# A change to a kernel

A Trainium2 kernel in raw Bass. Each change is traced through the code before it is run; then its result is given, and at the end why.

## The inputs

From the reference program:

~~~python
D_MODEL = 1024
BATCH = 1
SEQ = 512
DEPTH = 1
DEC_BATCH = 8
DEC_SEQ = 4
PAST_LEN = 2048
PAGE_SIZE = 128
D_MIX = D_MODEL
D_HGRN = D_MIX // 2
H_HGRN = 4
DK_HGRN = D_HGRN // H_HGRN
DV_HGRN = D_HGRN // H_HGRN
D_FOX = D_MIX - D_HGRN
H_FOX = 8
DH_FOX = D_FOX // H_FOX
D_FF = 2816
CHUNK_HGRN = 64
Q_BLOCK = 128
EPS = 1e-6
TINY = 1e-30
NEG = -1e30
D_IN = 4 * D_HGRN + 3 * D_FOX + H_FOX
kernel_name = 'hymba_hgrn2_fox_macaron_step'
_drawn_inputs = setup_inputs
def setup_inputs(seed: int = 0) -> dict:
    key = jax.random.key(seed)
    ks = jax.random.split(key, 24)
    n_pages = PAST_LEN // PAGE_SIZE
    n_used = DEC_BATCH * n_pages
    n_pool = n_used + max(1, n_used // 4)
    nrm = jax.random.normal
    f32 = jnp.float32
    page_table = jax.random.permutation(ks[0], n_pool)[:n_used].reshape(DEC_BATCH, n_pages).astype(jnp.int32)
    return {
        'x_prompt': nrm(ks[1], (BATCH, SEQ, D_MODEL), f32),
        'x_sample': nrm(ks[2], (DEC_BATCH, DEC_SEQ, D_MODEL), f32),
        'cache_k': nrm(ks[3], (DEPTH, n_pool, PAGE_SIZE, H_FOX, DH_FOX), f32),
        'cache_v': nrm(ks[4], (DEPTH, n_pool, PAGE_SIZE, H_FOX, DH_FOX), f32),
        'cache_logf': jax.nn.log_sigmoid(3.0 + nrm(ks[5], (DEPTH, n_pool, PAGE_SIZE, H_FOX), f32)),
        'state_hgrn': 0.5 * nrm(ks[6], (DEPTH, DEC_BATCH, H_HGRN, DK_HGRN, DV_HGRN), f32),
        'page_table': page_table,
        'norm_ffn1': 1.0 + 0.02 * nrm(ks[7], (DEPTH, D_MODEL), f32),
        'ffn1_w_in': nrm(ks[8], (DEPTH, D_MODEL, 2 * D_FF), f32) * D_MODEL ** -0.5,
        'ffn1_w_out': nrm(ks[9], (DEPTH, D_FF, D_MODEL), f32) * D_FF ** -0.5,
        'norm_mix': 1.0 + 0.02 * nrm(ks[10], (DEPTH, D_MODEL), f32),
        'w_in_mix': nrm(ks[11], (DEPTH, D_MODEL, D_IN), f32) * D_MODEL ** -0.5,
        'hgrn_lb': nrm(ks[12], (DEPTH, D_HGRN), f32),
        'fox_f_bias': 3.0 + 0.5 * nrm(ks[13], (DEPTH, H_FOX), f32),
        'hgrn_out_gain': 1.0 + 0.02 * nrm(ks[14], (DEPTH, D_HGRN), f32),
        'fox_out_gain': 1.0 + 0.02 * nrm(ks[15], (DEPTH, D_FOX), f32),
        'w_out_mix': nrm(ks[16], (DEPTH, D_MIX, D_MODEL), f32) * D_MIX ** -0.5,
        'norm_ffn2': 1.0 + 0.02 * nrm(ks[17], (DEPTH, D_MODEL), f32),
        'ffn2_w_in': nrm(ks[18], (DEPTH, D_MODEL, 2 * D_FF), f32) * D_MODEL ** -0.5,
        'ffn2_w_out': nrm(ks[19], (DEPTH, D_FF, D_MODEL), f32) * D_FF ** -0.5,
        'norm_final': 1.0 + 0.02 * nrm(ks[20], (D_MODEL,), f32),
    }
def setup_inputs(seed=0):
    import zlib
    import numpy as np
    out = dict(_drawn_inputs(seed))
    spreads = {}
    factors = {'norm_ffn1': 4.959,
     'hgrn_out_gain': 8.0,
     'fox_out_gain': 5.144,
     'norm_ffn2': 8.0,
     'norm_final': 2.963}
    for name, (base, spread) in spreads.items():
        noise = np.random.default_rng([zlib.crc32(name.encode()), seed]).standard_normal(out[name].shape)
        drawn = base * np.exp(spread * noise) if base else spread * noise
        out[name] = __import__('jax').numpy.asarray(drawn.astype(out[name].dtype))
    for name, factor in factors.items():
        out[name] = (out[name] * factor).astype(out[name].dtype)
    return out
~~~

## The kernel

This version passes the check below. Parts that the changes do not touch are left out, as marked.

~~~python
from contextlib import ExitStack
import numpy as np
import concourse.bass as bass
from concourse import mybir
F32 = mybir.dt.float32
F32R = mybir.dt.float32r
I32 = mybir.dt.int32
U8 = mybir.dt.uint8
ACT = mybir.ActivationFunctionType
ALU = mybir.AluOpType
AX_X = mybir.AxisListType.X
ds = bass.ds
P = 128
# ... lines 14 to 17 left out
SEQ = 512
DB, DS_ = 8, 4
NS = DB * DS_
T = SEQ + NS
HALF = T // 2
TT = SEQ // P
D_FF = 2816
KD = D // P
KF = D_FF // P
CHUNKS = (12, 10)
H_HG, H_FX, DH = 4, 8, 64
# ... lines 29 to 33 left out
UC = 2 * P
SLOT = max(CHUNKS) * UC
SCALE = DH ** -0.5
assert sum(CHUNKS) == KF and all(c % 2 == 0 for c in CHUNKS) and SEQ % P == 0
def build(nc, io):
    y_prompt, y_sample, k_prompt, v_prompt, lf_prompt, s_prompt, k_sample, v_sample, lf_sample, s_sample = io["outs"]
    ctx = ExitStack()
    with ctx:
        ROW = 4 * T
        X0 = (nc.sbuf_base + 63) // 64 * 64
        Z0 = X0 + KD * ROW
        T0 = Z0 + 2 * KD * ROW + 2 * CHUNKS[0] * ROW
# ... lines 46 to 48 left out
        def at(name, shape, dt, offset):
            size = int(np.prod(shape[1:])) * (1 if dt == U8 else 4)
            assert offset + size <= END, (name, offset + size, END)
            return nc.alloc_sbuf_tensor_at(name, shape, dt, offset=offset)
# ... lines 53 to 57 left out
        xT = at("xT", [P, KD, T], F32, X0)
        n_hi = [at("n1_hi", [P, KD, T], F32R, Z0), at("n2_hi", [P, KD, T], F32R, Z0 + 2 * CHUNKS[0] * ROW)]
        n_lo = [at("n1_lo", [P, KD, T], F32R, Z0 + KD * ROW),
# ... lines 61 to 64 left out
        pT = at("mix_projT", [P, MIX_TILES, T], F32, Z0 + 2 * KD * ROW)
        o_hi = at("mix_out_hi", [P, KD, T], F32R, Z0)
        o_lo = at("mix_out_lo", [P, KD, T], F32R, Z0 + KD * ROW)
        x_nat = at("x_nat", [P, TT + 1, D], F32, Z0 + 2 * KD * ROW)
        x_gained = at("x_gained", [P, KD, T], F32, Z0 + (2 * CHUNKS[0] + KD) * ROW)
        y_nat = at("y_nat", [P, TT + 1, D], F32, RING)
        a_n = at("ffn_a", [P, 2, HALF], F32, T0)
# ... lines 72 to 77 stand in the diff
        RSTD_AT = top[0]
        rstd = const("rstd", [P, 2, HALF])
        SUMSQ_AT = top[0]
        sumsq = const("sumsq", [P, T])
        SQ_AT = top[0]
        sq = const("sq", [P, T])
        MS_AT = top[0]
        ms = const("mean_sq", [P, T])
# ... lines 86 to 91 stand in the diff
        wf = const("w_forget", [P, KD, H_FX])
        wf_hi = const("w_forget_hi", [P, KD, H_FX], F32R)
        wf_lo = const("w_forget_lo", [P, KD, H_FX], F32R)
        ffT = const("forgetT", [H_FX, T])
        ps = ctx.enter_context(nc.psum_tensor("ps", [P, 8, 512], F32))
        def sem(name):
# ... lines 98 to 104 stand in the diff
        w_landed = [sem("w_landed0"), sem("w_landed1")]
        w_hi_ready = sem("w_hi_ready")
        w_lo_ready = sem("w_lo_ready")
# ... lines 108 to 114 stand in the diff
        a_ready = sem("a_ready")
        silu_done = sem("silu_done")
        gated_ready = sem("gated_ready")
        ghi_ready = sem("ghi_ready")
        g_ready = sem("g_ready")
        sq_done = sem("sq_done")
        sq_added = sem("sq_added")
        sumsq_ready = sem("sumsq_ready")
        ss_done = sem("ss_done")
        ms_ready = sem("ms_ready")
        root_ready = sem("root_ready")
        rstd_step = sem("rstd_step")
# ... lines 127 to 130 left out
        yt_done = [sem("yt_done0"), sem("yt_done1")]
        y_copied = [sem("y_copied0"), sem("y_copied1")]
# ... lines 133 to 135 left out
        IN_B, OUT_B = CHUNKS[1] // 2, KD // 4
        P_MIX_IN = IN_A + OUT_A + IN_B + OUT_B
# ... lines 138 to 144 stand in the diff
        Y_ROWS = [slice(0, P)] * TT + [slice(P - NS, P)]
        def halves(t):
            return t.rearrange("p (s c) -> p s c", s=2)
        def bank(b, n=HALF):
            return ps[:, b, 0:n]
        def unit_psum(j, t):
            return ps[:, 4 * j + 2 * t:4 * j + 2 * t + 2, 0:HALF]
        SS = unit_psum(1, 1)
        block = ctx.enter_context(nc.Block())
        T_Q, T_F, T_I, T_G, T_FQ, T_FK, T_FV = (4 * n for n in range(7))
# ... lines 155 to 157 left out
        NJ = D_FX // P
# ... lines 159 to 190 left out
        def mix_prologue_scalar(act):
            act.wait_ge(lb_step, 1)
            nc.scalar.activation(lb[:, :], lb[:, :], ACT.Exp).then_inc(lb_step, 1)
        def mix_prologue(dve):
# ... lines 195 to 205 left out
            dve.wait_ge(gains_landed, 16 * N_CONST_LOADS)
            nc.vector.tensor_tensor(lb[:, :], hg_lb[:, :], hg_lb[:, :], ALU.subtract).then_inc(lb_step, 1)
            dve.wait_ge(lb_step, 2)
            nc.vector.reciprocal(one_lb[:, :], lb[:, :]).then_inc(lb_step, 1)
# ... lines 210 to 212 left out
            nc.vector.tensor_tensor(lb[:, :], lb[:, :], lb[:, :], ALU.subtract).then_inc(lb_step, 1)
            dve.wait_ge(lb_step, 5)
            nc.vector.tensor_scalar(one_lb[:, :], lb[:, :], -1.0, 1.0, ALU.mult, ALU.add).then_inc(lb_step, 1)
        def make_mix_consts(pool):
# ... lines 217 to 227 left out
            nc.gpsimd.memset(fx_reset[:, SEQ:T:DS_], 0.0).then_inc(const_done, 1)
# ... lines 229 to 265 left out
        UNIT_TILES = ((0, 1), (2,), (3,))
# ... lines 267 to 270 left out
        B_KT, B_S, B_O, B_M, B_L, B_C, B_D = 0, 2, 3, 4, 5, 6, 7
        M_NEW, M_CUM, M_LF, M_PT, M_PTN, M_MAX, M_TOP, M_SUM, M_OUT = 0, 0, 64, 0, 256, 0, 0, 0, 0
        NR = DS_ * H_FX
# ... lines 274 to 445 left out
        def later_pages_tensor(pe):
            pe.wait_ge(lf_scan, H_FX + 1)
            pe.wait_ge(mix_consts, 1)
            pe.matmul(LATER, d_later[:, :], d_tot[:, :], start=True, stop=True, skip_group_check=True).then_inc(tot_done, 1)
# ... lines 450 to 480 left out
        def value_pair(sp, w, pages):
            b, half, k = VALUE_PAIRS[w]
            dst, landed, _ = value_slot(w)
# ... lines 484 to 496 left out
        def mix_sync(sp):
# ... lines 498 to 508 left out
            for x in range(TURNS):
# ... lines 510 to 513 left out
                if x == 4:
                    sp.wait_ge(lf_copied, 1)
                    sp.dma_start(lf_prompt[0, 0].rearrange("(i p) h -> p i h", p=P), lf_nat[:, 0:TT, :],
                                 allow_slow_non_contiguous=True).then_inc(lf_stored, 16)
# ... lines 518 to 637 left out
        def states_tensor(pe, x):
# ... lines 639 to 710 left out
            if 0 <= c < 2 * TT + 1:
# ... lines 712 to 715 left out
                src, i = (T_FK, c) if c < TT + 1 else (T_FV, c - TT - 1)
# ... lines 717 to 937 left out
                    act.wait_ge(h_pe.sem, h_pe.after("kt", i))
# ... lines 939 to 964 left out
                act.wait_ge(s_pe.sem, s_pe.after("kt"))
# ... lines 966 to 974 left out
                act.wait_ge(s_dve.sem, s_dve.after("ms"))
# ... lines 976 to 1053 left out
        def decode_scalar(act, x):
            b, i = divmod(x, 8)
            def query(b):
# ... lines 1057 to 1059 left out
                for p in range(2):
                    half = slice(p * DH, (p + 1) * DH)
                    dst = d_q[b % 2][half, :].rearrange("k (j c) -> k j c", j=NJ)[:, :, p:p + NR:H_FX]
                    nc.scalar.activation(dst, pT[half, T_FQ:T_FQ + NJ, SEQ + b * DS_:SEQ + (b + 1) * DS_], ACT.Copy,
                                         scale=SCALE).then_inc(dq_done, 1)
# ... lines 1065 to 1246 left out
                    dve.wait_ge(h_act.sem, h_act.after("root", i))
# ... lines 1248 to 1325 left out
                dve.wait_ge(s_act.sem, s_act.after("sq"))
                nc.vector.tensor_scalar(s_ms[:, :], s_ss[:, :], 1.0 / P, EPS, ALU.mult, ALU.add).then_inc(s_dve.sem, 1)
            if x == 26:
                dve.wait_ge(s_act.sem, s_act.after("root"))
# ... lines 1330 to 1444 left out
        def decode_vector(dve, x):
# ... lines 1446 to 1466 left out
            if i == 5 and 1 <= b <= DB:
                dve.wait_ge(lsB_done, b)
                nc.vector.reciprocal(d_ls[:, 4:5], ps[:, B_M, M_SUM:M_SUM + 1]).then_inc(w_step, 1)
# ... lines 1470 to 1472 left out
                for half in range(2):
                    src = slice(half * 2 * NR, (half + 1) * 2 * NR)
                    dst = slice((1 - half) * 2 * NR, (2 - half) * 2 * NR)
# ... lines 1476 to 1478 left out
            for c in range(DB):
                if x == OUT_AT[c]:
                    dve.wait_ge(oT_done, c + 1)
                    for p in range(2):
                        half = slice(p * DH, (p + 1) * DH)
                        src = ps[half, B_M, M_OUT:M_OUT + P].rearrange("d (j t a q) -> d j t a q", j=NJ, t=DS_, q=2)
# ... lines 1485 to 1488 left out
        def sums_vector(dve, x):
            b, i = divmod(x, 8)
            if i == 4 and 1 <= b <= DB:
# ... lines 1492 to 1495 left out
                nc.vector.tensor_tensor(d_ls[:, 2:3], d_ls[:, 0:1], d_ls[:, 1:2], ALU.add).then_inc(ls_step, 1)
# ... lines 1497 to 1499 left out
        def mix_vector(dve, split_lo):
# ... lines 1501 to 1536 left out
            nc.vector.tensor_scalar(flat_m, ps[:, B_L, 0:NJ * NS], 1.0 / DH, EPS, ALU.mult, ALU.add).then_inc(fs_v, 1)
# ... lines 1538 to 1611 left out
        def mix_gpsimd(pool):
            pool.wait_ge(ff_done, 1)
            nc.gpsimd.memset(d_vn[:, :], 0.0).then_inc(dvn_zero, 1)
            for x in range(TURNS):
# ... lines 1616 to 1633 left out
                for h in range(H_FX):
                    if x == (FOX_AT - 4 if h < 2 else unit_at(3 * (h - 2) + 2) + 1):
# ... lines 1636 to 1638 left out
                        picked = ident[0:H_FX, h:h + 1].to_broadcast([H_FX, SEQ])
                        nc.gpsimd.tensor_copy(k_aug[h % 2][AUG_Q, :], picked).then_inc(head_rows, 1)
# ... lines 1641 to 1657 stand in the diff
                    sp.dma_start(t[:, :], io[name][0].rearrange("(h p) -> p h", p=P),
                                 allow_slow_non_contiguous=True).then_inc(gains_landed, 16)
                sp.dma_start(page_ids[:, :], io["page_table"].rearrange("b (g o) -> (b g) o", o=1)).then_inc(gains_landed, 16)
                sp.dma_start(page_row[:, :], io["page_table"].rearrange("(o b) g -> o (b g)", o=1)).then_inc(gains_landed, 16)
                sp.dma_start(f_bias[:, :], io["fox_f_bias"][0].rearrange("(h o) -> h o", o=1)).then_inc(gains_landed, 16)
            def slot_free(pair, j, first=False):
                if not first:
                    sp.wait_ge(w_lo_ready, 2 * pair + j - 1)
            def load_gate_up(pair, tile, j, w, first=False):
# ... lines 1667 to 1672 stand in the diff
                slot_free(pair, j)
                dst = w_raw[j][:, 0:kt * UC].rearrange("p (k c) -> p k c", c=UC)
                src = w[0, k0 * P:(k0 + kt) * P, :].rearrange("(k p) n -> p k n", p=P)
                h = kt // 2
                sp.dma_start(dst[:, 0:h, :], src[:, 0:h, ds(unit * UC, UC)]).then_inc(w_landed[j], 16)
                sp.dma_start(dst[:, h:kt, :], src[:, h:kt, ds(unit * UC, UC)]).then_inc(w_landed[j], 16)
            def ffn_loads(p0, w_in, w_out, first):
# ... lines 1680 to 1708 left out
            for i in range(TT + 1):
                dst = y_prompt[0, i * P:(i + 1) * P, :] if i < TT else y_sample.rearrange("b t d -> (b t) d")
                for q in range(2):
                    half = slice(q * 512, (q + 1) * 512)
                    sp.wait_ge(y_copied[q], i + 1)
                    sp.dma_start(dst[:, half], y_nat[Y_ROWS[i], i, half]).then_inc(y_stored, 16)
# ... lines 1715 to 1717 left out
        def _(pe):
            pe.wait_ge(const_ready, 2)
            for i in range(TT + 1):
# ... lines 1721 to 1750 stand in the diff
                if drained_units:
                    pe.wait_ge(drained, drained_units)
                for s in range(2):
                    mm = pe.matmul(SS[:, s, :], ones[:, :], sumsq[:, s * HALF:(s + 1) * HALF], start=True, stop=True)
# ... lines 1755 to 1768 stand in the diff
                    if c == 0:
                        first_pair(p0, stage, n_hi[f], n_lo[f])
                    with pe.Fori(1 if c == 0 else 0, pairs) as i:
                        for j in range(2):
                            unit(i + p0, j, KD, n_hi[f], n_lo[f])
# ... lines 1774 to 1781 stand in the diff
                    p0 += KD // 4
            ffn(0, P_FFN[0], 0)
            first_pair(P_MIX_IN, 1, n_hi[0], n_lo[0])
            with pe.Fori(1, MIX_PAIRS) as i:
                for j in range(2):
                    unit(i + P_MIX_IN, j, KD, n_hi[0], n_lo[0])
            pe.wait_ge(wf_split, 2)
            pe.wait_ge(drained, 2 * P_MIX_OUT - 1)
# ... lines 1790 to 1817 left out
            mm.then_inc(ss_done, 1)
# ... lines 1819 to 1823 left out
            pe.wait_ge(ms_ready, 4)
# ... lines 1825 to 1829 left out
        def _(act):
            def split_hi(pair, j, kt, first=False):
                act.wait_ge(w_landed[j], pair * 32 + 32)
# ... lines 1833 to 1849 stand in the diff
                split_hi(pair + 1, j, next_kt)
                act.wait_ge(a_ready, q + 1)
                nc.scalar.activation(a_silu[:, :, :], a_n[:, :, :], ACT.Silu).then_inc(silu_done, 1)
                act.wait_ge(gated_ready, q + 1)
                nc.scalar.activation(halves(g_hi[f][:, ds(tile, 1), :].rearrange("p o t -> p (o t)")), g_f[:, :, :],
                                     ACT.Copy).then_inc(ghi_ready, 1)
            def ffn(f, p0, stage):
                q0 = f * KF
                for c, (kt, pairs) in enumerate(zip(CHUNKS, (IN_A, IN_B))):
# ... lines 1859 to 1870 left out
                    for i in range(KD // 4):
                        for j in range(2):
                            last = i == KD // 4 - 1
# ... lines 1874 to 1876 left out
                            else:
                                act.wait_ge(mm_done, 2 * (p0 + i) + j + 1)
                            if c == 1 and f == 0:
                                next_input(stage + 1, 2 * (2 * i + j))
                            if end:
                                two = range(4 * i + 2 * j, 4 * i + 2 * j + 2)
                                for d in two:
                                    act.wait_ge(x_ready, 2 * KD + d + 1)
                                    square(1, d)
                                for d in two:
                                    if d < KD - 1:
                                        nc.scalar.activation(x_gained[:, d, :], xT[:, d, :], ACT.Copy,
                                                             scale=gains[:, 3, d:d + 1]).then_inc(xg_ready, 1)
                    p0 += KD // 4
            def next_input(stage, d0):
                f = 0 if stage < 2 else 1
                for d in range(d0, d0 + 2):
# ... lines 1894 to 1905 stand in the diff
            ffn(0, P_FFN[0], 0)
            root_mean_square(2)
            with act.Fori(0, MIX_PAIRS - 1 - H_HG // 2) as i:
                for j in range(2):
                    split_hi(i + (P_MIX_IN + 1), j, KD)
# ... lines 1911 to 1917 left out
            mix_scalar(act, split_hi)
            for i in range(KD // 4):
                for j in range(2):
                    split_hi(P_MIX_OUT + i + 1, j, KD)
                    next_input(2, 2 * (2 * i + j))
# ... lines 1923 to 1929 stand in the diff
                                     scale=y_rstd[Y_ROWS[i], i:i + 1]).then_inc(y_copied[0], 1)
        @block.vector
        def _(dve):
            def split_lo(pair, j, kt):
                dve.wait_ge(w_hi_ready, 2 * pair + j + 1)
                nc.vector.tensor_tensor(w_lo[j][:, 0:kt * UC], w_raw[j][:, 0:kt * UC],
# ... lines 1936 to 1944 stand in the diff
                if d == 0:
                    return
# ... lines 1947 to 1949 left out
                nc.vector.tensor_tensor(sumsq[:, :], x_sq[f][:, 0, :] if d == 1 else sumsq[:, :], x_sq[f][:, d, :],
                                        ALU.add).then_inc(sq_summed, 1)
                if d == KD - 1:
                    dve.wait_ge(sq_summed, (f + 1) * (KD - 1))
                    dve.sem_inc(sumsq_ready, 1)
# ... lines 1955 to 1971 stand in the diff
                    mean_squares(stage)
                nc.vector.tensor_tensor(a_n[:, :, :], unit_psum(j, 0), rstd[:, :, :], ALU.mult).then_inc(a_ready, 1)
                nc.vector.tensor_tensor(b_n[:, :, :], unit_psum(j, 1), rstd[:, :, :], ALU.mult).then_inc(drained, 1)
                split_lo(pair + 1, j, next_kt)
                dve.wait_ge(silu_done, q + 1)
                dve.wait_ge(drained, 2 * pair + j + 1)
# ... lines 1978 to 1981 left out
                nc.vector.tensor_tensor(lo, g_f[:, :, :], hi.bitcast(F32), ALU.subtract).then_inc(g_ready, 1)
            def add_out(pair, j, i, weight, last, x_tiles=0):
                dve.wait_ge(mm_done, 2 * pair + j + 1)
                for t in range(2):
                    x = halves(xT[:, 4 * i + 2 * j + t, :])
                    op = nc.vector.scalar_tensor_tensor(x, unit_psum(j, t), weight, x, ALU.mult, ALU.add)
                    if last:
                        op.then_inc(x_ready, 1)
                if last:
                    dve.wait_ge(x_ready, x_tiles + 2)
# ... lines 1992 to 1994 left out
            def ffn(f, p0, stage):
                q0 = f * KF
                for c, (kt, pairs) in enumerate(zip(CHUNKS, (IN_A, IN_B))):
# ... lines 1998 to 2004 left out
                    for j in range(2):
                        tile = 2 * (pairs - 1) + j
                        gate_step(p0 + pairs - 1, j, q0 + tile, f, tile, kt)
                    p0 += pairs
                    q0 += kt
                    if f == 0 and c == 1:
                        page_sums_vector(dve)
                    for i in range(KD // 4):
# ... lines 2013 to 2040 stand in the diff
                                    ALU.subtract).then_inc(wf_split, 1)
            ffn(0, P_FFN[0], 0)
            def project_out(pair, j, tile):
                dve.wait_ge(mm_done, 2 * pair + j + 1)
                for t in range(2):
                    out = pT[:, ds(tile + t, 1), :].rearrange("p o t -> p (o t)")
                    op = nc.vector.tensor_tensor(halves(out), unit_psum(j, t), rstd[:, :, :], ALU.mult)
                op.then_inc(drained, 1)
            for j in range(2):
                if j == 0:
                    dve.wait_ge(mm_done, 2 * P_MIX_IN + 1)
# ... lines 2052 to 2063 left out
            project_out(P_MIX_OUT - 1, 1, MIX_TILES - 2)
            dve.wait_ge(ff_done, 1)
            nc.vector.tensor_tensor(halves(ffT[:, :]), ps[0:H_FX, 2:4, 0:HALF], rstd[0:H_FX, :, :],
                                    ALU.mult).then_inc(ff_ready, 1)
            mix_vector(dve, split_lo)
            split_lo(P_MIX_OUT, 1, KD)
# ... lines 2070 to 2094 stand in the diff
                                        y_rstd[Y_ROWS[i], i:i + 1], None, ALU.mult).then_inc(y_copied[1], 1)
        @block.gpsimd
        def _(pool):
            nc.gpsimd.memset(ones[:, :], 1.0).then_inc(const_ready, 1)
            pool.wait_ge(const_ready, 1)
# ... lines 2100 to 2124 stand in the diff
_OUTS = [(1, SEQ, D), (DB, DS_, D), (1, 1, SEQ, H_FX, DH), (1, 1, SEQ, H_FX, DH), (1, 1, SEQ, H_FX),
         (1, 1, H_HG, P, P), (1, DB, DS_, H_FX, DH), (1, DB, DS_, H_FX, DH), (1, DB, DS_, H_FX), (1, DB, H_HG, P, P)]
def kernel(**inputs):
# ... lines 2128 to 2130 left out
    arrays, io = {}, {}
    for name in _INS:
        a = np.ascontiguousarray(inputs[name])
        arrays[f"in_{name}"] = a
        io[name] = nc.dram_tensor(f"in_{name}", a.shape, mybir.dt.from_np(a.dtype), kind="ExternalInput").ap()
    io["outs"] = [nc.dram_tensor(f"out_{i}", s, F32, kind="ExternalOutput").ap() for i, s in enumerate(_OUTS)]
# ... lines 2137 to 2139 left out
~~~

## The check

Each version is built for the chip and then run in the instruction-level simulator with its race detector on. The run must end, and the outputs must be finite and agree with the reference within bounds. A version can fail by a data race, a semaphore race, a deadlock, NaN or inf, wrong values, a read of memory that it has not written, or a refusal by the build. The simulator fills memory that was never written with NaN and refuses most reads of bytes that still belong to an earlier tile.

## Change 1, to the kernel above

~~~diff
--- before.py
+++ after.py
@@ -72,6 +72,9 @@
         b_n = at("ffn_b", [P, 2, HALF], F32, T0 + ROW)
         a_silu = at("ffn_a_silu", [P, 2, HALF], F32, T0 + 2 * ROW)
         g_f = at("ffn_gated", [P, 2, HALF], F32, T0 + 3 * ROW)
+        gain_rows = at("gain_rows", [4 * KD, P], F32, T0)
+        sq_b = [[at(f"x_sq1_{n}", [P, T], F32, Z0 + (26 + n % 2 + 12 * (n // 2)) * ROW) for n in range(4)],
+                [at(f"x_sq2_{n}", [P, T], F32, Z0 + (16 + n) * ROW) for n in range(4)]]
         w_raw = [at(f"w_raw{s}", [P, SLOT], F32, RING + s * 4 * SLOT) for s in range(2)]
         w_hi = [at(f"w_hi{s}", [P, SLOT], F32R, RING + (2 + s) * 4 * SLOT) for s in range(2)]
         w_lo = [at(f"w_lo{s}", [P, SLOT], F32R, RING + (4 + s) * 4 * SLOT) for s in range(2)]
@@ -86,6 +89,7 @@
         y_ms, y_root, y_rstd = (at(f"y_{n}", [P, TT + 1], F32, MS_AT + 32 * i) for i, n in enumerate(("ms", "root", "rstd")))
         x_sq = [at("x_sq0", [P, KD, T], F32, Z0 + 2 * KD * ROW), at("x_sq1", [P, KD, T], F32, Z0 + 2 * CHUNKS[0] * ROW)]
         root = sq
+        y_warm = at("act_warm_out", [P, 1], F32, MS_AT)
         ident = const("ident", [P, P])
         ones = const("ones", [P, P])
         gains = const("gains", [P, 4, KD])
@@ -98,7 +102,10 @@
             return ctx.enter_context(nc.semaphore(name))
         const_ready = sem("const_ready")
         gains_landed = sem("gains_landed")
-        first_gain = sem("first_gain")
+        gain_rows_landed, gains_ready = sem("gain_rows_landed"), sem("gains_ready")
+        x0_hi, x0_lo = sem("x0_hi"), sem("x0_lo")
+        w0_landed, w0_hi, w0_lo = sem("w0_landed"), sem("w0_hi"), sem("w0_lo")
+        act_warm = sem("act_warm")
         x_squared = sem("x_squared")
         sq_summed = sem("sq_summed")
         x_landed = [sem(f"x_landed{i}") for i in range(TT + 1)]
@@ -108,7 +115,7 @@
         mm_done = sem("mm_done")
         drained = sem("drained")
         xt_done = sem("xt_done")
-        xt_copied = sem("xt_copied")
+        xt_copied = [sem("xt_copied0"), sem("xt_copied1")]
         x_ready = sem("x_ready")
         nhi_ready = sem("nhi_ready")
         n_ready = sem("n_ready")
@@ -138,7 +145,7 @@
         MIX_PAIRS = MIX_TILES // 4
         P_MIX_OUT = P_MIX_IN + MIX_PAIRS
         P_FFN[1] = P_MIX_OUT + KD // 4
-        N_CONST_LOADS = 10
+        N_CONST_LOADS = 7
         N_TOK = [P] * TT + [NS]
         LAST = slice(T - P, T)
         Y_COLS = [slice(i * P, (i + 1) * P) for i in range(TT)] + [LAST]
@@ -1641,17 +1648,12 @@
                         nc.gpsimd.tensor_copy(q_aug[h % 2][AUG_K, :], picked).then_inc(head_rows, 1)
         @block.sync
         def _(sp):
-            for i in range(TT + 1):
+            def load_x(i):
                 src = io["x_prompt"][0, i * P:(i + 1) * P, :] if i < TT else io["x_sample"].rearrange("b t d -> (b t) d")
                 sp.dma_start(x_nat[0:N_TOK[i], i, :], src).then_inc(x_landed[i], 16)
-            sp.dma_start(gains[:, 0, :], io["norm_ffn1"][0].rearrange("(k p) -> p k", p=P),
-                         allow_slow_non_contiguous=True).then_inc(first_gain, 16)
+            for i in range(3):
+                load_x(i)
             def small_loads():
-                for i, g in ((1, "norm_mix"), (2, "norm_ffn2")):
-                    sp.dma_start(gains[:, i, :], io[g][0].rearrange("(k p) -> p k", p=P),
-                                 allow_slow_non_contiguous=True).then_inc(gains_landed, 16)
-                sp.dma_start(gains[:, 3, :], io["norm_final"].rearrange("(k p) -> p k", p=P),
-                             allow_slow_non_contiguous=True).then_inc(gains_landed, 16)
                 sp.dma_start(wf[:, :, :], io["w_in_mix"][0].rearrange("(k p) n -> p k n", p=P)[:, :, D_IN - H_FX:D_IN],
                              allow_slow_non_contiguous=True).then_inc(gains_landed, 16)
                 for t, name in ((hg_lb, "hgrn_lb"), (hg_gain, "hgrn_out_gain"), (fx_gain, "fox_out_gain")):
@@ -1667,6 +1669,14 @@
                 slot_free(pair, j, first)
                 dst = w_raw[j][:, 0:KD * UC].rearrange("p (k c) -> p k c", c=UC)
                 src = w[0].rearrange("(k p) n -> p k n", p=P)
+                if first and j == 0:
+                    sp.dma_start(dst[:, :, 0:P], src[:, :, ds(tile * P, P)]).then_inc(w0_landed, 16)
+                    for i in range(3, TT + 1):
+                        load_x(i)
+                    for h in range(2):
+                        ks = slice(h * KD // 2, (h + 1) * KD // 2)
+                        sp.dma_start(dst[:, ks, P:UC], src[:, ks, ds(tile * P + D_FF, P)]).then_inc(w_landed[j], 16)
+                    return
                 sp.dma_start(dst[:, :, 0:P], src[:, :, ds(tile * P, P)]).then_inc(w_landed[j], 16)
                 sp.dma_start(dst[:, :, P:UC], src[:, :, ds(tile * P + D_FF, P)]).then_inc(w_landed[j], 16)
             def load_columns(pair, unit, j, w, k0, kt):
@@ -1721,30 +1731,55 @@
                 n = N_TOK[i]
                 pe.wait_ge(x_landed[i], 16)
                 for q in range(2):
-                    b = 2 * (i % 2) + q
+                    b = 4 + 2 * (i % 2) + q
                     if i >= 2:
-                        pe.wait_ge(xt_copied, 2 * (i - 2) + q + 1)
+                        pe.wait_ge(xt_copied[q], i - 1)
                     for d in range(4):
                         mm = pe.transpose(ps[:, b, d * P:d * P + n], x_nat[0:n, i, (4 * q + d) * P:(4 * q + d + 1) * P],
                                           ident[0:n, 0:n])
                     mm.then_inc(xt_done, 1)
-            def unit(pair, j, kt, x_hi, x_lo, x_wait=None, first=False, second_tile=None):
+                if i == 0:
+                    pe.wait_ge(gain_rows_landed, 16 * 4)
+                    pe.transpose(ps[:, 0, 0:4 * KD], gain_rows[:, :], ident[0:4 * KD, 0:4 * KD]).then_inc(xt_done, 1)
+            def products(j, kt, t, k, s, x_hi, x_lo):
+                w = [m[j][:, k * UC + t * P:k * UC + (t + 1) * P] for m in (w_hi, w_lo)]
+                for wp, xp in ((w[0], x_hi), (w[0], x_lo), (w[1], x_hi)):
+                    for half in s:
+                        mm = pe.matmul(bank(4 * j + 2 * t + half), wp, xp[:, k, half * HALF:(half + 1) * HALF],
+                                       start=(k == 0 and wp is w[0] and xp is x_hi), stop=(k == kt - 1 and wp is w[1]))
+                return mm
+            def first_unit(x_hi, x_lo):
+                pe.wait_ge(gains_ready, 1)
+                for half in range(2):
+                    for t in range(2):
+                        if half == 0:
+                            if t == 0:
+                                pe.wait_ge(w0_hi, 1)
+                                pe.wait_ge(w0_lo, 1)
+                            else:
+                                pe.wait_ge(w_hi_ready, 1)
+                                pe.wait_ge(w_lo_ready, 1)
+                        for k in range(KD):
+                            if t == 0:
+                                pe.wait_ge(x0_lo, KD * half + k + 1)
+                            mm = products(0, KD, t, k, (half,), x_hi, x_lo)
+                mm.then_inc(mm_done, 1)
+            def unit(pair, j, kt, x_hi, x_lo, x_wait=None, first=False, middle=None, second_tile=None):
                 pe.wait_ge(w_hi_ready, 2 * pair + j + 1)
                 pe.wait_ge(w_lo_ready, 2 * pair + j + 1)
                 if not first:
                     pe.wait_ge(drained, 2 * pair + j - 1)
-                for t in range(2):
-                    if t and second_tile:
+                order = [(t, k) for t in range(2) for k in range(kt)]
+                if x_wait is not None:
+                    order = [(t, k) for ks in (range(kt - 2), range(kt - 2, kt)) for t in range(2) for k in ks]
+                for t, k in order:
+                    if (t, k) == (0, kt - 2) and middle:
+                        middle()
+                    if (t, k) == (1, 0) and second_tile:
                         second_tile()
-                    for k in range(kt):
-                        if x_wait is not None and t == 0:
-                            x_wait(k)
-                        w = [s[j][:, k * UC + t * P:k * UC + (t + 1) * P] for s in (w_hi, w_lo)]
-                        for wp, xp in ((w[0], x_hi), (w[0], x_lo), (w[1], x_hi)):
-                            for s in range(2):
-                                mm = pe.matmul(bank(4 * j + 2 * t + s), wp, xp[:, k, s * HALF:(s + 1) * HALF],
-                                               start=(k == 0 and wp is w[0] and xp is x_hi),
-                                               stop=(k == kt - 1 and wp is w[1]))
+                    if x_wait is not None and t == 0:
+                        x_wait(k)
+                    mm = products(j, kt, t, k, range(2), x_hi, x_lo)
                 mm.then_inc(mm_done, 1)
             def sum_squares(stage, drained_units=0):
                 pe.wait_ge(sumsq_ready, stage)
@@ -1755,14 +1790,18 @@
                 mm.then_inc(ss_done, 1)
             def x_in(stage):
                 def wait(k):
-                    pe.wait_ge(n_ready, KD * stage + k + 1)
+                    pe.wait_ge(n_ready, KD * (stage - 1) + k + 1)
                 return wait
             def first_pair(p0, stage, x_hi, x_lo):
-                unit(p0, 0, KD, x_hi, x_lo, x_in(stage), first=(p0 == 0))
-                sum_squares(stage + 1, 2 * p0)
-                if stage == 1:
-                    later_pages_tensor(pe)
-                unit(p0, 1, KD, x_hi, x_lo, first=(p0 == 0), second_tile=lambda: pe.wait_ge(ms_ready, stage + 1))
+                if stage:
+                    unit(p0, 0, KD, x_hi, x_lo, x_in(stage))
+                    sum_squares(stage + 1, 2 * p0)
+                    if stage == 1:
+                        later_pages_tensor(pe)
+                else:
+                    first_unit(x_hi, x_lo)
+                unit(p0, 1, KD, x_hi, x_lo, first=(p0 == 0), middle=None if stage else lambda: sum_squares(1),
+                     second_tile=lambda: pe.wait_ge(ms_ready, stage + 1))
             def ffn(f, p0, stage):
                 done = f * KF
                 for c, (kt, pairs) in enumerate(zip(CHUNKS, (IN_A, IN_B))):
@@ -1774,8 +1813,8 @@
                     p0 += pairs
                     done += kt
                     def g_wait(k):
-                        if k == 0 or k == kt - 1:
-                            pe.wait_ge(g_ready, done - 1 if k == 0 else done)
+                        if k == 0 or k == kt - 2:
+                            pe.wait_ge(g_ready, done - 2 if k == 0 else done)
                     with pe.Fori(0, KD // 4) as i:
                         for j in range(2):
                             unit(i + p0, j, kt, g_hi[f], g_lo[f], g_wait)
@@ -1833,17 +1872,14 @@
                 if not first:
                     act.wait_ge(mm_done, 2 * pair + j - 1)
                 nc.scalar.activation(w_hi[j][:, 0:kt * UC], w_raw[j][:, 0:kt * UC], ACT.Copy).then_inc(w_hi_ready, 1)
-            def norm_in(stage, x_wait):
-                f = 0 if stage < 2 else 1
-                for d in range(KD):
-                    x_wait(d)
-                    nc.scalar.activation(n_hi[f][:, d, :], xT[:, d, :], ACT.Copy,
-                                         scale=gains[:, stage, d:d + 1]).then_inc(nhi_ready, 1)
             def square(f, d):
                 nc.scalar.activation(x_sq[f][:, d, :], xT[:, d, :], ACT.Square).then_inc(x_squared, 1)
             def root_mean_square(stage):
                 act.wait_ge(ms_ready, stage)
-                nc.scalar.activation(root[:, :], ms[:, :], ACT.Sqrt).then_inc(root_ready, 1)
+                r = rstd[:, :, :].rearrange("p s c -> p (s c)")
+                nc.scalar.activation(root[:, :], ms[:, :], ACT.Ln).then_inc(root_ready, 1)
+                act.wait_ge(root_ready, 2 * stage - 1)
+                nc.scalar.activation(r, root[:, :], ACT.Exp, scale=-0.5).then_inc(root_ready, 1)
             def gate_step(pair, j, q, f, tile, next_kt, stage=None):
                 if stage is not None:
                     root_mean_square(stage)
@@ -1894,12 +1930,52 @@
                     act.wait_ge(x_ready, KD * (stage - 1) + d + 1)
                     nc.scalar.activation(n_hi[f][:, d, :], xT[:, d, :], ACT.Copy,
                                          scale=gains[:, stage, d:d + 1]).then_inc(nhi_ready, 1)
-            act.wait_ge(first_gain, 16)
-            norm_in(0, lambda d: act.wait_ge(xt_copied, 2 * (TT + 1)))
-            split_hi(0, 0, KD, first=True)
+                for d in range(d0, d0 + 2):
+                    if d == 0:
+                        act.wait_ge(ss_done, stage)
+                    if d >= 5:
+                        act.wait_ge(sq_added, (KD - 1) * (stage - 1) + d - 4)
+                    nc.scalar.activation(sq_b[stage - 1][d % 4][:, :] if d else sumsq[:, :], xT[:, d, :], ACT.Square)\
+                        .then_inc(sq_done, 1)
+            def copy_x(i):
+                act.wait_ge(xt_done, 2 * i + 2 + min(i, 1))
+                src = ps[:, 5 + 2 * (i % 2), :].rearrange("p (d c) -> p d c", c=P)[:, :, 0:N_TOK[i]]
+                nc.scalar.activation(xT[:, 4:KD, i * P:i * P + N_TOK[i]], src, ACT.Copy).then_inc(xt_copied[1], 1)
+            def first_norm(half, tiles):
+                cols = slice(half * HALF, (half + 1) * HALF)
+                for d in tiles:
+                    act.wait_ge(xt_copied[d // 4], (3, TT + 1)[half])
+                    nc.scalar.activation(n_hi[0][:, d, cols], xT[:, d, cols], ACT.Copy, scale=gains[:, 0, d:d + 1])\
+                        .then_inc(x0_hi, 1)
+            def gate_columns(t):
+                return t[:, 0:KD * UC].rearrange("p (k c) -> p k c", c=UC)[:, :, 0:P]
+            def up_columns(t):
+                return t[:, 0:KD * UC].rearrange("p (k c) -> p k c", c=UC)[:, :, P:UC]
+            for g, name in enumerate(("norm_ffn1", "norm_mix", "norm_ffn2", "norm_final")):
+                src = io[name][0] if name != "norm_final" else io[name]
+                act.dma_start(gain_rows[g * KD:(g + 1) * KD, :], src.rearrange("(k p) -> k p", p=P))\
+                    .then_inc(gain_rows_landed, 16)
+            act.wait_ge(const_ready, 1)
+            nc.scalar.activation(y_warm[:, :], ones[:, 0:1], ACT.Copy).then_inc(act_warm, 1)
+            copy_x(0)
+            act.wait_ge(xt_done, 3)
+            nc.scalar.activation(gains[:, :, :].rearrange("p g k -> p (g k)"), ps[:, 0, 0:4 * KD], ACT.Copy)\
+                .then_inc(gains_ready, 1)
+            copy_x(1)
+            copy_x(2)
+            act.wait_ge(gains_ready, 1)
+            first_norm(0, range(4))
+            act.wait_ge(w0_landed, 16)
+            nc.scalar.activation(gate_columns(w_hi[0]), gate_columns(w_raw[0]), ACT.Copy).then_inc(w0_hi, 1)
+            first_norm(0, range(4, KD))
+            copy_x(3)
+            copy_x(4)
+            act.wait_ge(w_landed[0], 32)
+            nc.scalar.activation(up_columns(w_hi[0]), up_columns(w_raw[0]), ACT.Copy).then_inc(w_hi_ready, 1)
+            first_norm(1, range(KD))
+            split_hi(0, 1, KD, first=True)
             for d in range(KD):
                 square(0, d)
-            split_hi(0, 1, KD, first=True)
             act.wait_ge(gains_landed, 16 * N_CONST_LOADS)
             mix_prologue_scalar(act)
             nc.scalar.activation(wf_hi[:, :, :], wf[:, :, :], ACT.Copy).then_inc(wf_split, 1)
@@ -1923,7 +1999,7 @@
             ffn(1, P_FFN[1], 2)
             act.wait_ge(ms_ready, 4)
             nc.scalar.activation(y_root[:, :], y_ms[:, :], ACT.Sqrt).then_inc(root_ready, 1)
-            act.wait_ge(rstd_step, 16)
+            act.wait_ge(rstd_step, 10)
             for i in range(TT + 1):
                 act.wait_ge(yt_done[0], i + 1)
                 nc.scalar.activation(y_nat[Y_ROWS[i], i, 0:512], ps[Y_ROWS[i], 2 * (i % TT), :], ACT.Copy,
@@ -1936,9 +2012,8 @@
                                         w_hi[j][:, 0:kt * UC].bitcast(F32), ALU.subtract).then_inc(w_lo_ready, 1)
             def input_lo(stage, d):
                 f = 0 if stage < 2 else 1
-                if stage:
-                    dve.wait_ge(x_ready, KD * (stage - 1) + d + 1)
-                dve.wait_ge(nhi_ready, KD * stage + d + 1)
+                dve.wait_ge(x_ready, KD * (stage - 1) + d + 1)
+                dve.wait_ge(nhi_ready, KD * (stage - 1) + d + 1)
                 nc.vector.scalar_tensor_tensor(n_lo[f][:, d, :], xT[:, d, :], gains[:, stage, d:d + 1],
                                                n_hi[f][:, d, :].bitcast(F32), ALU.mult, ALU.subtract).then_inc(n_ready, 1)
             def add_square(f, d):
@@ -1955,17 +2030,15 @@
             def mean_squares(stage):
                 dve.wait_ge(ss_done, stage)
                 nc.vector.tensor_scalar(halves(ms[:, :]), SS, 1.0 / D, EPS, ALU.mult, ALU.add).then_inc(ms_ready, 1)
-                dve.wait_ge(root_ready, stage)
+                dve.wait_ge(root_ready, 2 * stage)
                 r = rstd[:, :, :].rearrange("p s c -> p (s c)")
-                nc.vector.reciprocal(r, root[:, :]).then_inc(rstd_step, 1)
-                dve.wait_ge(rstd_step, 4 * stage - 3)
                 nc.vector.tensor_tensor(root[:, :], r, r, ALU.mult).then_inc(rstd_step, 1)
-                dve.wait_ge(rstd_step, 4 * stage - 2)
+                dve.wait_ge(rstd_step, 3 * stage - 2)
                 nc.vector.scalar_tensor_tensor(root[:, :], root[:, :], -0.5, ms[:, :], ALU.mult, ALU.mult)\
                     .then_inc(rstd_step, 1)
-                dve.wait_ge(rstd_step, 4 * stage - 1)
+                dve.wait_ge(rstd_step, 3 * stage - 1)
                 nc.vector.scalar_tensor_tensor(r, root[:, :], 1.5, r, ALU.add, ALU.mult).then_inc(rstd_step, 1)
-                dve.wait_ge(rstd_step, 4 * stage)
+                dve.wait_ge(rstd_step, 3 * stage)
             def gate_step(pair, j, q, f, tile, next_kt, stage=None):
                 dve.wait_ge(mm_done, 2 * pair + j + 1)
                 if stage is not None:
@@ -2013,28 +2086,44 @@
                         for j in range(2):
                             last = i == KD // 4 - 1
                             add_out(p0 + i, j, i, 0.5, c == 1, KD * stage + 4 * i + 2 * j)
-                            if not (last and f == 1 and c == 1):
-                                split_lo(p0 + i + 1, j, KD if last else kt)
                             if c == 1 and f == 0:
                                 for t in range(2):
                                     input_lo(stage + 1, 4 * i + 2 * j + t)
+                            if not (last and f == 1 and c == 1):
+                                split_lo(p0 + i + 1, j, KD if last else kt)
                             if c == 1 and f == 1:
                                 for t in range(2):
                                     add_square(1, 4 * i + 2 * j + t)
                     p0 += KD // 4
-            for i in range(TT + 1):
-                for q in range(2):
-                    dve.wait_ge(xt_done, 2 * i + q + 1)
-                    src = ps[:, 2 * (i % 2) + q, :].rearrange("p (d c) -> p d c", c=P)[:, :, 0:N_TOK[i]]
-                    nc.vector.tensor_copy(xT[:, 4 * q:4 * q + 4, i * P:i * P + N_TOK[i]], src).then_inc(xt_copied, 1)
-            dve.wait_ge(xt_copied, 2 * (TT + 1))
-            dve.wait_ge(first_gain, 16)
-            for d in range(KD):
-                input_lo(0, d)
-            split_lo(0, 0, KD)
+            def copy_x(i):
+                dve.wait_ge(xt_done, 2 * i + 1 + min(i, 1))
+                src = ps[:, 4 + 2 * (i % 2), :].rearrange("p (d c) -> p d c", c=P)[:, :, 0:N_TOK[i]]
+                nc.vector.tensor_copy(xT[:, 0:4, i * P:i * P + N_TOK[i]], src).then_inc(xt_copied[0], 1)
+            def first_norm(half, tiles):
+                cols = slice(half * HALF, (half + 1) * HALF)
+                for d in tiles:
+                    dve.wait_ge(x0_hi, KD * half + d + 1)
+                    nc.vector.scalar_tensor_tensor(n_lo[0][:, d, cols], xT[:, d, cols], gains[:, 0, d:d + 1],
+                                                   n_hi[0][:, d, cols].bitcast(F32), ALU.mult, ALU.subtract)\
+                        .then_inc(x0_lo, 1)
+            def first_columns(t, half):
+                return t[:, 0:KD * UC].rearrange("p (k c) -> p k c", c=UC)[:, :, half * P:(half + 1) * P]
+            for i in range(3):
+                copy_x(i)
+            first_norm(0, range(4))
+            dve.wait_ge(w0_hi, 1)
+            nc.vector.tensor_tensor(first_columns(w_lo[0], 0), first_columns(w_raw[0], 0),
+                                    first_columns(w_hi[0], 0).bitcast(F32), ALU.subtract).then_inc(w0_lo, 1)
+            first_norm(0, range(4, KD))
+            copy_x(3)
+            copy_x(4)
+            dve.wait_ge(w_hi_ready, 1)
+            nc.vector.tensor_tensor(first_columns(w_lo[0], 1), first_columns(w_raw[0], 1),
+                                    first_columns(w_hi[0], 1).bitcast(F32), ALU.subtract).then_inc(w_lo_ready, 1)
+            first_norm(1, range(KD))
+            split_lo(0, 1, KD)
             for d in range(KD):
                 add_square(0, d)
-            split_lo(0, 1, KD)
             mix_prologue(dve)
             dve.wait_ge(wf_split, 1)
             nc.vector.tensor_tensor(wf_lo[:, :, :], wf[:, :, :], wf_hi[:, :, :].bitcast(F32),
@@ -2070,25 +2159,25 @@
             for i in range(KD // 4):
                 for j in range(2):
                     add_out(P_MIX_OUT + i, j, i, 1.0, True, KD + 4 * i + 2 * j)
-                    split_lo(P_MIX_OUT + i + 1, j, KD)
                     for t in range(2):
                         input_lo(2, 4 * i + 2 * j + t)
+                    split_lo(P_MIX_OUT + i + 1, j, KD)
             ffn(1, P_FFN[1], 2)
             nc.vector.tensor_scalar(x_gained[:, KD - 1, :], xT[:, KD - 1, :], gains[:, 3, KD - 1:KD], None, ALU.mult)\
                 .then_inc(xg_last, 1)
             dve.wait_ge(ss_done, 4)
             nc.vector.tensor_scalar(y_ms[:, :], ps[:, 7, 0:TT + 1], 1.0 / D, EPS, ALU.mult, ALU.add).then_inc(ms_ready, 1)
-            dve.wait_ge(root_ready, 4)
+            dve.wait_ge(root_ready, 7)
             nc.vector.reciprocal(y_rstd[:, :], y_root[:, :]).then_inc(rstd_step, 1)
-            dve.wait_ge(rstd_step, 13)
+            dve.wait_ge(rstd_step, 10)
             nc.vector.tensor_tensor(y_root[:, :], y_rstd[:, :], y_rstd[:, :], ALU.mult).then_inc(rstd_step, 1)
-            dve.wait_ge(rstd_step, 14)
+            dve.wait_ge(rstd_step, 11)
             nc.vector.scalar_tensor_tensor(y_root[:, :], y_root[:, :], -0.5, y_ms[:, :], ALU.mult, ALU.mult)\
                 .then_inc(rstd_step, 1)
-            dve.wait_ge(rstd_step, 15)
+            dve.wait_ge(rstd_step, 12)
             nc.vector.scalar_tensor_tensor(y_rstd[:, :], y_root[:, :], 1.5, y_rstd[:, :], ALU.add, ALU.mult)\
                 .then_inc(rstd_step, 1)
-            dve.wait_ge(rstd_step, 16)
+            dve.wait_ge(rstd_step, 10)
             for i in range(TT + 1):
                 dve.wait_ge(yt_done[1], i + 1)
                 nc.vector.tensor_scalar(y_nat[Y_ROWS[i], i, 512:D], ps[Y_ROWS[i], 2 * (i % TT) + 1, :],
@@ -2100,25 +2189,20 @@
             nc.gpsimd.affine_select(ident[:, :], ones[:, :], pattern=[[-1, P]], compare_op=ALU.is_equal, fill=0.0,
                                     base=0, channel_multiplier=1).then_inc(const_ready, 1)
             make_mix_consts(pool)
-            def squares(stage, x_wait):
-                for d in range(KD):
-                    x_wait(d)
-                    n = (stage - 1) * KD + d
-                    if d == 0:
-                        pool.wait_ge(ss_done, stage)
-                        nc.gpsimd.tensor_tensor(sumsq[:, :], xT[:, d, :], xT[:, d, :], ALU.mult).then_inc(sq_added, 1)
-                        continue
-                    pool.wait_ge(sq_added, n)
-                    nc.gpsimd.tensor_tensor(sq[:, :], xT[:, d, :], xT[:, d, :], ALU.mult).then_inc(sq_done, 1)
-                    pool.wait_ge(sq_done, n - stage + 1)
-                    add = nc.gpsimd.tensor_tensor(sumsq[:, :], sumsq[:, :], sq[:, :], ALU.add)
-                    add.then_inc(sq_added, 1)
-                pool.wait_ge(sq_added, stage * KD)
+            def squares(stage):
+                for d in range(1, KD):
+                    n = (KD - 1) * (stage - 1) + d
+                    pool.wait_ge(sq_done, KD * (stage - 1) + d + 1)
+                    if d > 1:
+                        pool.wait_ge(sq_added, n - 1)
+                    nc.gpsimd.tensor_tensor(sumsq[:, :], sumsq[:, :], sq_b[stage - 1][d % 4][:, :], ALU.add)\
+                        .then_inc(sq_added, 1)
+                pool.wait_ge(sq_added, (KD - 1) * stage)
                 pool.sem_inc(sumsq_ready, 1)
             gather_logs(pool)
-            squares(1, lambda d: pool.wait_ge(x_ready, d + 1))
+            squares(1)
             mix_gpsimd(pool)
-            squares(2, lambda d: pool.wait_ge(x_ready, KD + d + 1))
+            squares(2)
 _INS = ["x_prompt", "x_sample", "cache_k", "cache_v", "cache_logf", "state_hgrn", "page_table", "norm_ffn1",
         "ffn1_w_in", "ffn1_w_out", "norm_mix", "w_in_mix", "hgrn_lb", "fox_f_bias", "hgrn_out_gain", "fox_out_gain",
         "w_out_mix", "norm_ffn2", "ffn2_w_in", "ffn2_w_out", "norm_final"]
~~~

### Trace

**1. The hunks.**
- New names: `gain_rows` at `T0` (over `a_n`), `sq_b` in the `Z0` region, `y_warm` at `MS_AT` (over `ms`); new semaphores; `xt_copied` split in two; `N_CONST_LOADS` 10 to 7.
- Sync: three x tiles first, three gain DMAs removed, first weight load split (`w0_landed`).
- PE: x transposes move to banks 4 to 7; gains transpose into bank 0; `first_unit`; new (t, k) order; `n_ready` base and `g_wait` changed; `sum_squares(1)` moves into `middle`.
- ACT: Sqrt becomes Ln then Exp into `rstd`; squares into `sq_b`; new prologue; final wait `rstd_step` 16 to 10.
- DVE: `mean_squares` drops the reciprocal; `input_lo` before `split_lo`; new prologue; tail waits 13, 14, 15, 16 become 10, 11, 12, 10.
- Pool: `squares` only adds.

**2. `gains_landed`.** Remaining loads: `wf` 1, the loop 3, `page_ids`, `page_row`, `f_bias` 3: seven, matching 7. `gain_rows_landed`: four DMAs, wait 64, the full total.

**3. `xt_done`.** All increments sit on PE instructions, and the Trainium skill, page "TensorE: Matmul & The Clock Gate", states that matmuls start and finish in program order. Values: i=0 gives 1, 2, the gains transpose 3; i=1 gives 4, 5; i=4 gives 10, 11. DVE waits `2*i+1+min(i,1)`: 1, 4, 6, 8, 10. ACT waits 2, 5, 7, 9, 11, and 3 for the gains. All match. DVE reads banks 4/6, ACT banks 5/7 and 0. Is bank 4 overwritten at i=2 before the copy of i=0? `pe.wait_ge(xt_copied[q], i - 1)` is 1 at i=2 and 3 at i=4, which covers tile i−2, and each `xt_copied` has one producer.

**4. `first_norm` and `first_unit`.** HALF = 272 columns need tiles 0 to 2: the wait is 3; the second half waits 5. DVE waits `x0_hi` at `8*half+d+1`, which carries ACT's waits on `xt_copied` and `gains_ready`. `first_unit` writes bank 0 after `gains_ready`, so after ACT's read. Half h, tile t uses bank 2t+h, one group per bank, with `start` at k=0. `w0_landed` (16) and `w_landed[0]` (32, two DMAs) keep the later `pair*32+32` counts. `w_hi_ready` 1 comes from the up columns, 2 from `split_hi(0, 1)`, as before. Unit (0,1) writes banks 4 to 7 after `x0_lo` 16, which follows `xt_copied` 5 on both semaphores. Closed.

**5. Aliases.** `gain_rows` over `a_n`: PE reads it at `xt_done` 3; `a_n` is first written after `mm_done` 1, later on the PE queue. `y_warm` over `ms`: `act_warm` has no waiter, but DVE writes `ms` only after `ss_done` 1, which follows later ACT instructions (the squares). `x_sq0` over `x_nat`: ACT squares after `xt_done` 11. `sq_b[0]` uses rows 26, 27, 38, 39; `sq_b[1]` rows 16 to 19. The offsets of `g_hi` and `g_lo` are left out, so this overlap cannot be settled.

**6. `sum_squares(1)` in `middle`.** With `x_wait` None the order is t-major; `middle` runs at (0, 6). `SS` is banks 6 and 7, while t=0 accumulates in banks 4 and 5. `second_tile` waits `ms_ready` 1 before (1, 0) overwrites 6 and 7. DVE reaches `mean_squares(1)` after `mm_done` 1 and `ss_done` 1, neither of which needs unit (0,1) to finish, so no cycle forms.

**7. Squares.** Stage 1: ACT raises `sq_done` to d+1; Pool waits d+1 for d ≥ 1, which covers the d=0 write into `sumsq`. Slot d%4: d=5 reuses slot 1 and waits `sq_added` 1, d=7 waits 3; d=4 uses slot 0 for the first time. Stage 2: d=5 waits 7+1 = 8. Pool chains its own adds with `n - 1`. The d=0 write waits `ss_done` ≥ stage. Consistent.

**8. `n_ready`, `nhi_ready`, `g_ready`.** Stage 0 no longer raises either n counter, so base `KD*(stage-1)` is right. Tiles k < kt−2 need `done-2`, the last two need `done`; the new order issues them last for both t.

**9. `mean_squares`.** ACT raises `root_ready` twice per stage: Ln at 2s−1, Exp at 2s; DVE waits 2s. Three `rstd_step` increments per stage give 3s−2, 3s−1, 3s. exp(−0.5·ln ms) is the inverse root, then the Newton step as before; `ms` ≥ EPS keeps Ln finite. Can Exp overwrite `rstd` while the earlier stage still reads it? It follows `ms_ready`, raised by a later DVE instruction than those reads. After three stages `root_ready` = 6 and `rstd_step` = 9; the final Sqrt makes 7, matching `dve.wait_ge(root_ready, 7)`.

**10. The tail.** From 9: `reciprocal(y_rstd, y_root)` gives 10; `tensor_tensor(y_root, y_rstd, y_rstd)` 11; the −0.5 step 12; `scalar_tensor_tensor(y_rstd[:, :], y_root[:, :], 1.5, y_rstd[:, :], ...)` 13. The inner waits 10, 11, 12 are right. In the passing code the last value was 12+4 = 16 and both readers waited for it. Do the readers now wait for the final write of `y_rstd`? ACT has `act.wait_ge(rstd_step, 10)`, met by the reciprocal alone. Its other wait is `yt_done[0]`, raised by PE; PE's printed wait there is `ms_ready` 4, which DVE raises before the reciprocal, so it says nothing of the Newton write. ACT's read `scale=y_rstd[Y_ROWS[i], i:i + 1]` is therefore unordered against DVE's write at 13. The PE lines 1825 to 1829 are left out.

**11. The DVE side.** `dve.wait_ge(rstd_step, 10)` after the last write is already met, so it holds nothing. The next instruction is `tensor_scalar(..., y_rstd[Y_ROWS[i], i:i + 1], ...)`, a pointer scalar written by the instruction just before. The Trainium skill, page "VectorE: DVE Perf Modes", warns that a same-engine read-after-write without a semaphore reads such a per-partition scalar stale. `yt_done[1]` carries no DVE progress past `ms_ready` 4 on the printed lines.

**12. A semaphore race instead?** `rstd_step` has one producer, and value 10 comes only from the reciprocal, so the waits are unambiguous, only too low. Values are finite either way, and an unrefined `y_rstd` differs little; whatever the difference, the race itself is what should be reported rather than wrong values.

**13. Forecast.** Steps 2 to 9 close, apart from the `sq_b` placement that rests on unprinted offsets. Steps 10 and 11 show reads of `y_rstd` on ACT and DVE with no ordering after the write at `rstd_step` 13; the missing edge holds on every schedule. The run is expected to stop on a data race on `y_rstd` in the final normalisation.

Verdict before the run: it fails with a data race (chance of passing: 3 in 100).

### Result

The version failed with a data race.

~~~text
RaceCondition: Single-core race (core 0)
WRITE(y_rstd_89) without proper synchronization with prior op READ(y_rstd_89) which is Activation instruction #608, but this WRITE is only synchronized with Activation instructions through #607.
Prior Instruction I-9892 : ACT Activation wait:S[yt_done0]>=1 out=[dt.float32@y_nat_63_set:[[5120, 128], [1, 512]]] in=[dt.float32@ps_set:[[4096, 128], [1, 512]], 0, dt.float32@y_rstd_89_set:[[5, 128], [1, 1]], 0] func=ActivationFunctionType.Copy  update:S[y_copied0]++1
Current Instruction I-11907 : DVE TensorScalarPtr wait:S[rstd_step]>=12 out=[dt.float32@y_rstd_89_set:[[5, 128], [1, 5]]] in=[dt.float32@y_root_88_set:[[5, 128], [1, 5]], 1.5, dt.float32@y_rstd_89_set:[[5, 128], [1, 5]]] op0=AluOpType.add reverse0=False op1=AluOpType.mult reverse1=False apply_transpose=False is_tensor_scalar_addr=False is_scalar_tensor_tensor=True is_tensor_tensor_scan=False negate_second_output=False  update:S[rstd_step]++1
~~~

## Trying a fix

Steps 10 and 11 found it. The message pairs ACT's read of `y_rstd` (I-9892, only `yt_done0` >= 1) with DVE's Newton write (I-11907, `rstd_step` >= 12), which raises 13. Both readers' waits on `rstd_step` 10 pass at the reciprocal; both must require 13.

~~~diff
--- before.py
+++ after.py
@@ -2000,5 +2000,5 @@
             act.wait_ge(ms_ready, 4)
             nc.scalar.activation(y_root[:, :], y_ms[:, :], ACT.Sqrt).then_inc(root_ready, 1)
-            act.wait_ge(rstd_step, 10)
+            act.wait_ge(rstd_step, 13)
             for i in range(TT + 1):
                 act.wait_ge(yt_done[0], i + 1)
@@ -2178,5 +2178,5 @@
             nc.vector.scalar_tensor_tensor(y_rstd[:, :], y_root[:, :], 1.5, y_rstd[:, :], ALU.add, ALU.mult)\
                 .then_inc(rstd_step, 1)
-            dve.wait_ge(rstd_step, 10)
+            dve.wait_ge(rstd_step, 13)
             for i in range(TT + 1):
                 dve.wait_ge(yt_done[1], i + 1)
~~~

Three stages leave `rstd_step` at 9 and the tail adds four, so 13 is reached only by the final write of `y_rstd`. ACT and DVE then read it after that write. Nothing in those four DVE instructions waits on the copies behind the new waits, so no cycle forms. The remaining risk is a second fault hidden by the first, above all `sq_b` over `g_hi` or `g_lo`, whose offsets are left out. Chance of passing: 88 in 100.

The patched version passed the check.

The run confirms that both waits at 13 let the check pass; the patched version was not run on a chip. The patch cures the fault, because neither of the two readers that scale `y_nat` by `y_rstd` starts before its last write, and it gives up nothing of the change. The two waits were tried together, so neither the ScalarE wait nor the VectorE wait was tested alone.

## Why change 1 failed

The deciding rule is a count, taken from the code: readers that need the final value of something refined in place must be ordered after its last write, here by a wait for the count that this write raises. The earlier kernel was protected because both readers waited for 16, which was 12 from the three stages plus 4 in the tail.

A chip would be exposed too (not run): the Trainium skill, page "Trainium Architecture — The Big Picture", says engines synchronise only through semaphores, so early tiles could take the unrefined scale.

The trace in hindsight. Step 10 decided it, and the result settles its doubt over the left-out PE lines: `yt_done[0]` at 1 carries no order after the Newton write. Step 1 miscounts: the sync hunk removes four gain DMAs, not three, namely the `norm_ffn1` load on `first_gain` and three loads on `gains_landed`. The count of seven in step 2 is right, and the verdict does not rest on this.

The message does not report step 11's second fault, the VectorE wait at 10; the patched version raises that wait to 13 as well. Step 5's `sq_b` placement rested on unprinted offsets; the patched version keeps it, and the check found no fault there. Step 12's "differs little" was a guess that no run measured.

To carry over. When a change alters how many increments a stage adds to a running semaphore, recount it through to the last producer and check every later absolute wait on every engine, above all the waits that release readers of a value refined in place.
